# A change to a kernel

A Trainium2 kernel in Tile for eight cores. Each change is traced through the code before it is run; then its result is given, and at the end why.

## The inputs

From the reference program:

~~~python
D_MODEL = 1024
BATCH = 1
SEQ = 1024
DEPTH = 1
NSA_HEADS = 8
NSA_KV_GROUPS = 2
NSA_HEAD_DIM = 64
CMP_LEN = 32
CMP_STRIDE = 16
CMP_HIDDEN = 128
SLC_LEN = 64
N_SELECT = 16
WINDOW = 512
Q_BLOCK = 128
FORCE_SCORE = 1e4
HGRN_HEADS = 4
HGRN_KEY_DIM = 128
HGRN_VAL_DIM = 128
HGRN_CHUNK = 64
D_FF = -(-8 * D_MODEL // (3 * 256)) * 256
RMS_EPS = 1e-6
NSA_WIDTH = NSA_HEADS * NSA_HEAD_DIM
NSA_KV_WIDTH = NSA_KV_GROUPS * NSA_HEAD_DIM
HGRN_KEY_WIDTH = HGRN_HEADS * HGRN_KEY_DIM
HGRN_VAL_WIDTH = HGRN_HEADS * HGRN_VAL_DIM
MIX_WIDTH = NSA_WIDTH + HGRN_VAL_WIDTH
IN_SIZES = (NSA_WIDTH,) + (NSA_KV_WIDTH,) * 6 + (3 * NSA_HEADS, HGRN_KEY_WIDTH, HGRN_KEY_WIDTH, HGRN_VAL_WIDTH, HGRN_VAL_WIDTH)
IN_WIDTH = sum(IN_SIZES)
kernel_name = 'nsa_hgrn2_hybrid_layer'
_drawn_inputs = setup_float32
def setup_float32(seed: int = 0) -> dict:
    key = jax.random.key(0)
    k = jax.random.split(key, 17)
    f32 = jnp.float32
    dh = NSA_HEAD_DIM
    def nrm(kk, shape, scale):
        return jax.random.normal(kk, shape, f32) * scale
    return {
        'x': nrm(k[0], (BATCH, SEQ, D_MODEL), 1.0),
        'norm_mix': 1.0 + nrm(k[1], (DEPTH, D_MODEL), 0.02),
        'w_in': nrm(k[2], (DEPTH, D_MODEL, IN_WIDTH), D_MODEL ** -0.5),
        'q_norm': 1.0 + nrm(k[3], (DEPTH, dh), 0.02),
        'k_norm': 1.0 + nrm(k[4], (DEPTH, 3, dh), 0.02),
        'cmp_pos_k': nrm(k[5], (DEPTH, CMP_LEN, dh), 0.5),
        'cmp_pos_v': nrm(k[6], (DEPTH, CMP_LEN, dh), 0.5),
        'cmp_k_w1': nrm(k[7], (DEPTH, CMP_LEN * dh, CMP_HIDDEN), (CMP_LEN * dh) ** -0.5),
        'cmp_k_w2': nrm(k[8], (DEPTH, CMP_HIDDEN, dh), CMP_HIDDEN ** -0.5),
        'cmp_v_w1': nrm(k[9], (DEPTH, CMP_LEN * dh, CMP_HIDDEN), (CMP_LEN * dh) ** -0.5),
        'cmp_v_w2': nrm(k[10], (DEPTH, CMP_HIDDEN, dh), CMP_HIDDEN ** -0.5),
        'hgrn_lb_logits': nrm(k[11], (DEPTH + 1, HGRN_KEY_WIDTH), 0.5),
        'hgrn_o_norm': 1.0 + nrm(k[12], (DEPTH, HGRN_VAL_DIM), 0.02),
        'w_out': nrm(k[13], (DEPTH, MIX_WIDTH, D_MODEL), MIX_WIDTH ** -0.5),
        'norm_ffn': 1.0 + nrm(k[14], (DEPTH, D_MODEL), 0.02),
        'w_gate_up': nrm(k[15], (DEPTH, D_MODEL, 2 * D_FF), D_MODEL ** -0.5),
        'w_down': nrm(k[16], (DEPTH, D_FF, D_MODEL), D_FF ** -0.5),
    }
def setup_float32(seed=0):
    import zlib
    import numpy as np
    out = dict(_drawn_inputs(seed))
    spreads = {}
    factors = {'norm_mix': 4.07,
     'q_norm': 8.0,
     'k_norm': 8.0,
     'cmp_pos_k': 2.792,
     'hgrn_o_norm': 7.136,
     'norm_ffn': 13.1,
     'cmp_pos_v': 4.645}
    for name, (base, spread) in spreads.items():
        noise = np.random.default_rng([zlib.crc32(name.encode()), seed]).standard_normal(out[name].shape)
        drawn = base * np.exp(spread * noise) if base else spread * noise
        out[name] = jnp.asarray(drawn.astype(out[name].dtype))
    for name, factor in factors.items():
        out[name] = (out[name] * factor).astype(out[name].dtype)
    return out
def setup_inputs():
    return {k: jnp.asarray(v).astype(jnp.bfloat16) for k, v in setup_float32(0).items()}
~~~

## The kernel

This version passes the check below.

~~~python
import concourse.bass as bass
from concourse import mybir
bf = mybir.dt.bfloat16
f16 = mybir.dt.float16
f32 = mybir.dt.float32
u8 = mybir.dt.uint8
u16 = mybir.dt.uint16
ACT = mybir.ActivationFunctionType
ALU = mybir.AluOpType
AX = mybir.AxisListType
GROUPS = [list(range(8))]
NEG = -1.0e30
EPS = 1e-6
FMIN = 4.5e-5
def input_shard_spec():
    return {
        "x": (None, ("core_a", "core_b", "hbm"), None),
        "hgrn_lb_logits": (None, ("core_a", "core_b")),
        "hgrn_o_norm": (None, "hbm"),
    }
def after(tc, late, early, sync=True):
    cls = mybir.DependencyClass.Sync if sync else mybir.DependencyClass.NoSync
    tc.add_manual_dep(late.ins, early.ins.name, mybir.DependencyInfo(cls, mybir.DependencyReason.DATA), reason="order")
class Pinned:
    def __init__(self, tc, eng):
        self.tc, self.eng = tc, eng
    def __getattr__(self, name):
        f = getattr(self.eng, name)
        return lambda *a, **k: self.tc.keep_in_program_order(f(*a, **k))
def kernel(tc, ins, outs):
    nc = tc.nc
    V, S, G, T, SP = nc.vector, nc.scalar, nc.gpsimd, nc.tensor, nc.sync
    x = ins["x"][0]
    w_in = ins["w_in"][0].rearrange("(k p) n -> p k n", p=128)
    out = outs[0][0]
    wg_cm = tc.sbuf_pool(name="wgu", bufs=1)
    wpool = wg_cm.__enter__()
    pw_cm = tc.sbuf_pool(name="pwo", bufs=1, side="right")
    pw = pw_cm.__enter__()
    pc_cm = tc.sbuf_pool(name="pc", bufs=1)
    pc = pc_cm.__enter__()
    p0_cm = tc.sbuf_pool(name="p0", bufs=1)
    p0 = p0_cm.__enter__()
    p1_cm = tc.sbuf_pool(name="p1", bufs=1)
    p1 = p1_cm.__enter__()
    psA_cm = tc.psum_pool(name="psA", bufs=2)
    psA = psA_cm.__enter__()
    psW_cm = tc.psum_pool(name="psW", bufs=2)
    psW = psW_cm.__enter__()
    psB_cm = tc.psum_pool(name="psB", bufs=2)
    psB = psB_cm.__enter__()
    def pA(shape, dt=f32):
        return psA.tile(shape, dt, name="pa", tag="pa")
    def pB(shape, dt=f32):
        return psB.tile(shape, dt, name="pb", tag="pb")
    def pW(shape, dt=f32):
        return psW.tile(shape, dt, name="pw", tag="pw")
    wgu = wpool.tile([128, 7, 5632], bf, name="wgu")
    wo = pw.tile([128, 8, 1024], bf, name="wo")
    xs = pc.tile([128, 1024], bf, name="xs")
    SP.dma_start(out=xs[:], in_=x[:, :])
    prm = p1.tile([8, 128], bf, name="prm", offset=3072)
    S.dma_start(out=prm[:], in_=ins["norm_mix"][0].rearrange("(k p) -> k p", p=128))
    prm2 = p1.tile([37, 128], bf, name="prm2", offset=3328)
    V.memset(prm2[:], 1.0)
    wkvp = p1.tile([128, 8, 768], bf, name="wkvp", offset=8192)
    for q in range(2):
        SP.dma_start(out=wkvp[:, 4 * q:4 * q + 4, :], in_=w_in[:, 4 * q:4 * q + 4, 512:1280])
    pid = SP.partition_id()
    g4 = pid // 4
    h2 = pid // 2
    def colseg(dst, off, n):
        return SP.dma_start(out=dst, in_=w_in[:, :, bass.ds(off, n)])
    w5 = p1.tile([128, 8, 128], bf, name="w5", offset=0)
    w1t = p1.tile([128, 8, 64], bf, name="w1t", offset=2048)
    w4 = p1.tile([128, 8, 128], bf, name="w4", offset=6144)
    wkv = p1.tile([128, 32, 128], bf, name="wkv", offset=8192)
    wt = p1.tile([128, 8, 132], bf, name="wt", offset=42048)
    kvcT = p1.tile([128, 8, 128], f16, name="kvcT", offset=18432)
    colseg(w1t[:], pid * 64, 64)
    G.dma_start(out=prm2[0:32, 64:128], in_=ins["cmp_pos_k"][0])
    G.dma_start(out=prm2[0:32, 0:64], in_=ins["cmp_pos_v"][0])
    G.dma_start(out=prm2[32:34, :], in_=ins["hgrn_lb_logits"][:, :])
    G.dma_start(out=prm2[34:35, 0:64], in_=ins["q_norm"][:, :])
    G.dma_start(out=prm2[35:36, :].rearrange("o (a d) -> o a d", a=2), in_=ins["k_norm"][:, 1:3, :])
    G.dma_start(out=prm2[36:37, 0:64], in_=ins["k_norm"][0][0:1, :])
    on_b = p0.tile([128, 64], bf, name="on_b")
    nfb = pc.tile([128, 8], bf, name="nfb")
    wk2 = p0.tile([128, 64], bf, name="wk2")
    wv2 = p0.tile([128, 64], bf, name="wv2")
    def mid_loads(gate):
        for d in (
            colseg(w5[:], h2 * 128 + 1816, 128),
            colseg(w4[:], h2 * 128 + 1304, 128),
        ):
            after(tc, d, gate)
    def late_loads(gate):
        ds = [
            SP.dma_start(out=wkv[64:128], in_=ins["cmp_k_w1"][0].rearrange("(l p) h -> p l h", p=64)),
            SP.dma_start(out=wkv[0:64], in_=ins["cmp_v_w1"][0].rearrange("(l p) h -> p l h", p=64)),
            SP.dma_start(out=wk2[:], in_=ins["cmp_k_w2"][0]),
            SP.dma_start(out=wv2[:], in_=ins["cmp_v_w2"][0]),
            colseg(wt[:, :, 0:64], pid * 64 + 2328, 64),
            colseg(wt[:, :, 64:128], pid * 64 + 2840, 64),
            colseg(wt[:, :, 128:131], pid * 3 + 1280, 3),
            SP.dma_start(out=on_b[:], in_=ins["hgrn_o_norm"][:, :].partition_broadcast(128)),
            SP.dma_start(out=nfb[:], in_=ins["norm_ffn"][0].rearrange("(k p) -> p k", p=128)),
        ]
        wov = ins["w_out"][0]
        wgv = ins["w_gate_up"][0].rearrange("(k p) n -> p k n", p=128)
        for k in range(7):
            ds.append(SP.dma_start(out=wgu[:, k, :], in_=wgv[:, k, :]))
            if k == 5:
                ds.append(SP.dma_start(out=wo[:], in_=wov.rearrange("(k p) n -> p k n", p=128)))
        for q, d in enumerate(ds):
            after(tc, d, gate)
            if q:
                after(tc, d, ds[q - 1], False)
    idb = pc.tile([128, 128], bf, name="idb")
    G.memset(idb[:], 1.0)
    G.affine_select(out=idb[:], in_=idb[:], compare_op=ALU.is_equal, fill=0.0, base=0, pattern=[[-1, 128]], channel_multiplier=1)
    idh = p0.tile([128, 128], f16, name="idh")
    G.tensor_copy(idh[:], idb[:])
    epsc = pc.tile([128, 1], f32, name="epsc")
    V.memset(epsc[:], EPS)
    zt = p0.tile([128, 128], bf, name="zt")
    V.memset(zt[:], 0.0)
    def fill(n):
        ps = pW([128, 512])
        for _ in range(n):
            mm = T.matmul(ps[:], lhsT=zt[:], rhs=zt[:].unsqueeze(1).to_broadcast([128, 4, 128]), start=True, stop=True)
        return mm
    fill(9)
    S.preload_act_table_set("natural_log_exp_and_others")
    scr = p0.tile([128, 1024], bf, name="E", tag="E", bufs=5)
    ss = p0.tile([128, 1], f32, name="ss")
    S.activation(scr[:], xs[:], ACT.Square, accum_out=ss[:])
    rx1 = p0.tile([128, 1], f32, name="rx1")
    S.activation(ss[:], ss[:], ACT.Ln, scale=1.0 / 1024, bias=epsc[:])
    rstd = S.activation(rx1[:], ss[:], ACT.Exp, scale=-0.5)
    xh = p0.tile([128, 1024], f16, name="E", tag="E", bufs=5)
    V.tensor_scalar_mul(xh[:], xs[:], rx1[:])
    ptp = pB([128, 8], bf)
    T.transpose(ptp[:], prm[:], idb[0:8, 0:8])
    nmT = pc.tile([128, 8], f32, name="nmT")
    V.tensor_copy(nmT[:], ptp[:])
    xl_ = []
    xT = []
    for a in range(2):
        ptx = pB([128, 4, 128], f16)
        for k in range(4):
            T.transpose(ptx[:, k, :], xh[:, (4 * a + k) * 128:(4 * a + k + 1) * 128], idh[:])
        xl = p0.tile([128, 4, 128], f16, name="E", tag="E", bufs=5)
        V.tensor_tensor(xl[:], ptx[:], nmT[:, 4 * a:4 * a + 4].unsqueeze(2).to_broadcast([128, 4, 128]), ALU.mult)
        xl_.append(xl)
        xT.append(p1.tile([128, 8, 4, 128], f16, name=f"xT{a}", offset=21568 + 8192 * a))
    with tc.collective(replica_groups=GROUPS, shared_outs=[xT[0][:], xT[1][:]], sems=2) as cc:
        incs = []
        for a in range(2):
            incs.append(cc.remote_dma_broadcast_einops(xT[a][:].rearrange("p r k t -> p r (k t)"), xl_[a][:].rearrange("p k t -> p (k t)"), remote_sem=cc.sems[a], repeat="R p f -> S p R f"))
        for a in range(2):
            cc.wait_inc(cc.sems[a], incs[a], acquire=[xT[a][:]])
    mC = p0.tile([128, 128], bf, name="mC")
    V.memset(mC[:], 0.0)
    G.affine_select(out=mC[:], in_=mC[:], compare_op=ALU.is_ge, fill=NEG, base=0, pattern=[[-1, 128]], channel_multiplier=1)
    mE = p0.tile([128, 128], bf, name="mE")
    V.memset(mE[:], 0.0)
    G.affine_select(out=mE[:], in_=mE[:], compare_op=ALU.is_gt, fill=NEG, base=0, pattern=[[1, 128]], channel_multiplier=-1)
    mM = p0.tile([128, 8, 63], bf, name="mM")
    V.memset(mM[:], 0.0)
    G.affine_select(out=mM[:], in_=mM[:], compare_op=ALU.is_ge, fill=NEG, base=-31, pattern=[[128, 8], [-16, 63]], channel_multiplier=1)
    bd = p0.tile([128, 128], bf, name="bd")
    V.memset(bd[:], 0.0)
    V.memset(bd[0:64, 0:64], 1.0)
    V.memset(bd[64:128, 64:128], 1.0)
    mDf = p0.tile([128, 128], f32, name="E", tag="E", bufs=5)
    V.memset(mDf[:], 1.0)
    G.affine_select(out=mDf[:], in_=mDf[:], compare_op=ALU.is_ge, fill=0.0, base=0, pattern=[[1, 128]], channel_multiplier=-1)
    G.affine_select(out=mDf[:], in_=mDf[:], compare_op=ALU.is_ge, fill=0.0, base=0, pattern=[[-16, 8], [0, 16]], channel_multiplier=1)
    mD = p0.tile([128, 128], u8, name="mD")
    G.tensor_copy(mD[:], mDf[:])
    onec = p0.tile([128, 1], f32, name="onec")
    V.memset(onec[:], 1.0)
    qa = p0.tile([128, 1024], f16, name="qa")
    ksa = p0.tile([128, 1024], f16, name="ksa")
    kwa = p0.tile([128, 1024], f16, name="kwa")
    kca = p0.tile([128, 64], f16, name="kca")
    V.memset(qa[64:128, :], 0.0)
    for t, r, n in ((ksa, 0, 1024), (kwa, 1, 1024), (kca, 2, 64)):
        V.memset(t[64:128, :], 1.0)
        G.affine_select(out=t[64:128, :], in_=t[64:128, :], compare_op=ALU.is_equal, fill=0.0, base=-r, pattern=[[0, n]], channel_multiplier=1)
    VV = p0.tile([128, 8, 3, 65], bf, name="VV")
    V.memset(VV[:, :, :, 64:65], 1.0)
    vca = p0.tile([64, 65], bf, name="vca")
    V.memset(vca[:, 64:65], 1.0)
    pkv = pA([128, 1024])
    for k in range(8):
        for lo, hi in ((0, 512), (512, 768)):
            kvm = T.matmul(pkv[:, lo:hi], lhsT=xl_[k // 4][:, k % 4, :], rhs=wkvp[:, k, lo:hi], start=(k == 0), stop=(k == 7))
        if k == 4:
            kvmm = kvm
    kv = pkv[:, 0:768].rearrange("p (b g d) -> p b g d", b=6, g=2)
    ksw = kv[:, 2:6:2]
    sk = p0.tile([128, 2, 2, 64], f32, name="z", tag="z", bufs=3)
    S.activation(sk[:], ksw, ACT.Square)
    rk4 = p0.tile([128, 2, 2], f32, name="rk4")
    V.tensor_reduce(rk4[:], sk[:], axis=AX.X, op=ALU.add)
    S.activation(rk4[:], rk4[:], ACT.Ln, scale=1.0 / 64, bias=epsc[:])
    rstd = S.activation(rk4[:], rk4[:], ACT.Exp, scale=-0.5)
    kn = p1.tile([128, 2, 256], f16, name="kn", offset=20480)
    V.tensor_tensor(kn[:, :, 0:128].rearrange("p g (b d) -> p b g d", b=2), ksw, rk4[:].unsqueeze(3).to_broadcast([128, 2, 2, 64]), ALU.mult)
    S.activation(kn[:, :, 128:192], kv[:, 1], ACT.Copy)
    S.activation(kn[:, :, 192:256], kv[:, 0], ACT.Copy)
    ptp = pB([128, 37], bf)
    T.transpose(ptp[:], prm2[:], idb[0:37, 0:37])
    prT = p0.tile([128, 37], f32, name="prT")
    V.tensor_copy(prT[:], ptp[:])
    pos = p0.tile([128, 32], bf, name="pos")
    V.tensor_copy(pos[:], ptp[:, 0:32])
    V.tensor_scalar_mul(prT[0:64, 34:35], prT[0:64, 34:35], 0.125)
    gn1 = prT[0:64, 34:35]
    gn2 = prT[:, 35:36]
    gn0 = prT[0:64, 36:37]
    pk1 = p0.tile([128, 2, 4, 256], f16, name="z", tag="z", bufs=3)
    pk2 = p0.tile([128, 2, 4, 128], f16, name="E", tag="E", bufs=5)
    V.tensor_copy(pk1[:, :, 0, 128:192].bitcast(bf), kv[:, 3])
    V.tensor_copy(pk1[:, :, 0, 192:256].bitcast(bf), kv[:, 5])
    Tk = Pinned(tc, T)
    pf_ = pW([128, 512])
    for _ in range(8):
        Tk.matmul(pf_[:], lhsT=zt[:], rhs=zt[:].unsqueeze(1).to_broadcast([128, 4, 128]), start=True, stop=True)
    ptk = pB([128, 4, 128], f16)
    for g in range(2):
        for e in range(2):
            tr = Tk.transpose(ptk[:, g * 2 + e, :], kn[:, g, e * 128:(e + 1) * 128], idh[:])
    V.tensor_scalar_mul(pk1[:, :, 0, 0:128], ptk[:, 0:4:2, :], gn2)
    S.activation(pk2[:, :, 0, :], ptk[:, 1:4:2, :], ACT.Copy)
    for g in range(2):
        V.tensor_copy(pk1[:, g, 1:4, :], pk1[:, g, 0:1, :].to_broadcast([128, 3, 256]))
        V.tensor_copy(pk2[:, g, 1:4, :], pk2[:, g, 0:1, :].to_broadcast([128, 3, 128]))
    rk1 = p1.tile([128, 8, 256], f16, name="rk1", offset=37952)
    with tc.collective(replica_groups=GROUPS, shared_outs=[rk1[:], kvcT[:]], sems=2) as cc:
        i1 = cc.remote_dma_broadcast_einops(rk1[:].bitcast(u16), pk1[:].rearrange("p g q f -> p (g q) f").bitcast(u16), remote_sem=cc.sems[0], rearrange="R p S f -> S p R f")
        i2 = cc.remote_dma_broadcast_einops(kvcT[:], pk2[:].rearrange("p g q f -> p (g q) f"), remote_sem=cc.sems[1], rearrange="R p S f -> S p R f")
        cc.wait_inc(cc.sems[0], i1, acquire=[rk1[:]])
        cc.wait_inc(cc.sems[1], i2, acquire=[kvcT[:]])
    G.tensor_copy(ksa[0:64, :].rearrange("p (r t) -> p r t", r=8), rk1[0:64, :, 0:128])
    G.tensor_copy(kwa[0:64, :].rearrange("p (r t) -> p r t", r=8), rk1[64:128, :, 0:128])
    vcopy = G.tensor_copy(VV[:, :, 0:2, 0:64], rk1[:, :, 128:256].bitcast(bf).rearrange("p r (b d) -> p r b d", b=2))
    def xr(k, hh):
        return xT[k // 4][:, hh * 4:hh * 4 + 4, k % 4, :]
    mid_loads(kvmm)
    V, S, T, G = Pinned(tc, V), Pinned(tc, S), Pinned(tc, T), Pinned(tc, G)
    H0, H1 = slice(0, 512), slice(512, 1024)
    def proj_h(ps, w, hh):
        for k in range(8):
            T.matmul(ps[:, hh * 512:(hh + 1) * 512], lhsT=w[:, k, :], rhs=xr(k, hh), start=(k == 0), stop=(k == 7))
    lb = p0.tile([128, 1], f32, name="lb")
    oml = p0.tile([128, 1], f32, name="oml")
    nom = p0.tile([128, 1], f32, name="nom")
    fg = p0.tile([128, 1024], f32, name="fg")
    bx = p0.tile([128, 1025], f32, name="bx")
    b = bx[:, 1:1025]
    kk = p0.tile([128, 1024], bf, name="kk")
    qq = p0.tile([128, 1024], bf, name="qq")
    hq = p1.tile([128, 1024], f32, name="hq", offset=0)
    def ebuf():
        return p0.tile([128, 1024], bf, name="E", tag="E", bufs=5)
    def zbuf():
        return p0.tile([128, 1024], f32, name="z", tag="z", bufs=3)
    V.tensor_tensor(lb[:], prT[:, 33:34], prT[:, 32:33], ALU.subtract)
    V.tensor_scalar_min(lb[:], lb[:], 42.0)
    S.activation(lb[:], lb[:], ACT.Exp)
    V.tensor_scalar_add(lb[:], lb[:], 1.0)
    V.reciprocal(lb[:], lb[:])
    V.tensor_scalar_max(lb[:], lb[:], FMIN)
    V.tensor_scalar(oml[:], lb[:], -1.0, 1.0, op0=ALU.mult, op1=ALU.add)
    V.tensor_scalar_mul(nom[:], oml[:], -1.0)
    G.memset(bx[:, 0:1], 0.0)
    pq = pA([128, 1024])
    for k in range(8):
        for hh in range(2):
            mm = T.matmul(pq[:64, hh * 512:(hh + 1) * 512], lhsT=w1t[:, k, :], rhs=xr(k, hh), start=(k == 0), stop=(k == 7))
        if k == 4:
            late_loads(mm)
    sqt = ebuf()
    S.activation(sqt[:64], pq[:64], ACT.Square)
    tg = p0.tile([128, 1024], f16, name="tg", tag="tg", bufs=1)
    V.tensor_scalar_mul(tg[:64], pq[:64], gn1)
    pf = pA([128, 1024])
    proj_h(pf, w5, 0)
    lnt = zbuf()
    for hs in (H0, H1):
        pn = pB([128, 512])
        T.matmul(pn[:64], lhsT=bd[:64, :64], rhs=sqt[:64, hs], start=True, stop=True)
        S.activation(lnt[:64, hs], pn[:64], ACT.Ln, scale=1.0 / 64, bias=epsc[:64])
    V.tensor_scalar_max(fg[:, H0], pf[:, H0], -42.0)
    S.activation(fg[:, H0], fg[:, H0], ACT.Exp, scale=-1.0)
    rt = p0.tile([128, 1024], f16, name="E", tag="E", bufs=5)
    S.activation(rt[:64], lnt[:64], ACT.Exp, scale=-0.5)
    proj_h(pf, w5, 1)
    V.tensor_tensor(qa[0:64, :], tg[0:64, :], rt[0:64, :], ALU.mult)
    V.tensor_scalar_max(fg[:, H1], pf[:, H1], -42.0)
    l1 = zbuf()
    def logs(hs):
        S.activation(l1[:, hs], fg[:, hs], ACT.Ln, bias=1.0)
        S.activation(fg[:, hs], fg[:, hs], ACT.Ln, scale=lb[:], bias=1.0)
    def scan(hh):
        hs = slice(hh * 512, (hh + 1) * 512)
        V.tensor_tensor_scan(out=bx[:, 1 + hh * 512:513 + hh * 512], data0=fg[:, hs], data1=l1[:, hs], initial=bx[:, hh * 512:hh * 512 + 1], op0=ALU.add, op1=ALU.subtract)
    logs(H0)
    S.activation(fg[:, H1], fg[:, H1], ACT.Exp, scale=-1.0)
    scan(0)
    ph = pA([128, 1024])
    proj_h(ph, w4, 0)
    logs(H1)
    V.tensor_scalar_max(hq[:, H0], ph[:, H0], -42.0)
    S.activation(hq[:, H0], hq[:, H0], ACT.Exp, scale=-1.0)
    scan(1)
    sq = ebuf()
    S.activation(l1[:], l1[:], ACT.Exp, scale=-1.0)
    def zsub(view_b, ref, shape_pat, z=None, **kw):
        z = z or zbuf()
        G.tensor_tensor(z[:].rearrange(shape_pat, **kw), view_b, ref, ALU.subtract)
        return z
    b16 = b.rearrange("p (n c) -> p n c", c=16)
    b128 = b.rearrange("p (n c) -> p n c", c=128)
    s128 = bx[:, 0:1024].rearrange("p (n c) -> p n c", c=128)
    z16 = zsub(b16, b16[:, :, 7:8].to_broadcast([128, 64, 16]), "p (n c) -> p n c", c=16)
    z128 = zsub(b128, b128[:, :, 127:128].to_broadcast([128, 8, 128]), "p (n c) -> p n c", c=128)
    hb = p0.tile([128, 2], f32, name="hb")
    hx = p0.tile([128, 2, 63], f32, name="hx")
    phs = [pB([128, 64]), pB([128, 64])]
    rows = [slice(64, 128), slice(0, 64)]
    for l in range(32):
        for u in range(2):
            T.matmul(phs[u][:, 63:64], lhsT=wkv[rows[u], l, :], rhs=pos[rows[u], l:l + 1], start=(l == 0), stop=(l == 31))
    for l in range(32):
        for u in range(2):
            T.matmul(phs[u][:, 0:63], lhsT=wkv[rows[u], l, :], rhs=kvcT[rows[u]].rearrange("p r t -> p (r t)")[:, l:l + 993:16], start=(l == 0), stop=(l == 31))
    for u in range(2):
        V.tensor_copy(hb[:, u:u + 1], phs[u][:, 63:64])
        V.tensor_scalar_add(hx[:, u, :], phs[u][:, 0:63], hb[:, u:u + 1])
    h2t = p0.tile([128, 2, 63], f32, name="h2t")
    V.tensor_tensor(h2t[:], hx[:], hx[:], ALU.mult)
    V.tensor_scalar(h2t[:], h2t[:], 0.044715, 1.0, op0=ALU.mult, op1=ALU.add)
    V.tensor_tensor(h2t[:], h2t[:], hx[:], ALU.mult)
    V.tensor_scalar_max(h2t[:], h2t[:], -26.0)
    S.activation(h2t[:], h2t[:], ACT.Exp, scale=-1.5957691216057308)
    S.activation(h2t[:], h2t[:], ACT.Ln, bias=1.0)
    S.activation(h2t[:], h2t[:], ACT.Exp, scale=-1.0)
    e16p = ebuf()
    S.activation(e16p[:], z16[:], ACT.Exp)
    V.tensor_scalar(kk[:], l1[:], nom[:], oml[:], op0=ALU.mult, op1=ALU.add)
    sg = p0.tile([128, 8, 67], f32, name="sg")
    hg = p0.tile([128, 8, 67], f32, name="hg")
    sgg = p0.tile([128, 8, 64], bf, name="sgg")
    def values(c0):
        n = min(3, 8 - c0)
        pt = pB([128, 3, 131])
        for i in range(n):
            for k in range(8):
                T.matmul(pt[:, i, :], lhsT=xT[k // 4][:, c0 + i, k % 4, :], rhs=wt[:, k, 0:131], start=(k == 0), stop=(k == 7))
        return pt[:, 0:n, :], c0, n
    def values_out(pt, c0, n):
        S.activation(VV[:, c0:c0 + n, 2, 0:64], pt[:, :, 0:64], ACT.Copy)
        S.activation(hg[:, c0:c0 + n, :], pt[:, :, 64:131], ACT.Copy)
    maxm = p0.tile([128, 8, 3], f32, name="maxm")
    negm = p0.tile([128, 8, 3], f16, name="negm")
    def rm_sel(i):
        q = qa[:, i * 128:(i + 1) * 128]
        ps = pA([128, 1024]) if i >= 4 else pW([128, 512])
        nk = (i + 1) * 128
        for lo in range(0, nk, 512):
            hi = min(nk, lo + 512)
            T.matmul(ps[:, lo:hi], lhsT=q, rhs=ksa[:, lo:hi], start=True, stop=(hi != nk))
        T.matmul(ps[:, nk - 128:nk], lhsT=idb[:], rhs=mC[:], start=False, stop=True)
        V.tensor_reduce(maxm[:, i, 0:1], ps[:, 0:nk], axis=AX.X, op=ALU.max)
    def rm_win(i):
        q = qa[:, i * 128:(i + 1) * 128]
        nk = (i + 1) * 128
        ps = pA([128, 1024]) if i >= 4 else pW([128, 512])
        k0 = max(0, i - 4) * 128
        nw = nk - k0
        for lo in range(0, nw, 512):
            hi = min(nw, lo + 512)
            T.matmul(ps[:, lo:hi], lhsT=q, rhs=kwa[:, k0 + lo:k0 + hi], start=True, stop=False)
            if lo == 0 and i >= 4:
                T.matmul(ps[:, 0:128], lhsT=idb[:], rhs=mE[:], start=False, stop=(hi != nw))
            if hi == nw:
                T.matmul(ps[:, nw - 128:nw], lhsT=idb[:], rhs=mC[:], start=False, stop=True)
        V.tensor_reduce(maxm[:, i, 1:2], ps[:, 0:nw], axis=AX.X, op=ALU.max)
    def finish_max(g, *between):
        i = 4 * g
        pcm = pB([128, 4, 63])
        for ii in range(4):
            T.matmul(pcm[:, ii, :], lhsT=qa[:, (i + ii) * 128:(i + ii + 1) * 128], rhs=kca[:, 0:63], start=True, stop=False)
            T.matmul(pcm[:, ii, :], lhsT=idb[:], rhs=mM[:, i + ii, :], start=False, stop=True)
        ncm = p0.tile([128, 4], f32, name="ncm", tag="ncm", bufs=2)
        V.tensor_reduce(ncm[:], pcm[:], axis=AX.X, op=ALU.max)
        V.tensor_scalar_max(maxm[:, 4 * g:4 * g + 4, 2], ncm[:], -60000.0)
        V.tensor_scalar_mul(negm[:, 4 * g:4 * g + 4, :], maxm[:, 4 * g:4 * g + 4, :], -1.0)
        for f in between:
            f()
        pm = pB([128, 512])
        for i in range(4):
            T.matmul(pm[64:67, i * 128:(i + 1) * 128], lhsT=negm[:, 4 * g + i, :], rhs=idh[:], start=True, stop=True)
        V.tensor_copy(qa[64:67, g * 512:(g + 1) * 512], pm[64:67, :])
    def warm(n):
        ps = pW([128, 512])
        for _ in range(n):
            T.matmul(ps[:], lhsT=zt[:], rhs=zt[:].unsqueeze(1).to_broadcast([128, 4, 128]), start=True, stop=True)
    rm_sel(0)
    rm_win(0)
    proj_h(ph, w4, 1)
    V.tensor_scalar_max(hq[:, H1], ph[:, H1], -42.0)
    rm_sel(1)
    rm_win(1)
    v0 = values(0)
    S.activation(hq[:, H1], hq[:, H1], ACT.Exp, scale=-1.0)
    values_out(*v0)
    gl = p0.tile([128, 2, 63], f16, name="gl")
    V.tensor_tensor(gl[:], hx[:], h2t[:], ALU.mult)
    pk = pB([128, 2, 64])
    T.matmul(pk[:64, 0, 0:63], lhsT=wk2[:], rhs=gl[:, 0, :], start=True, stop=True)
    T.matmul(pk[:63, 1, :], lhsT=gl[:, 1, :], rhs=wv2[:], start=True, stop=True)
    ksq = p0.tile([64, 63], bf, name="ksq")
    S.activation(ksq[:], pk[:64, 0, 0:63], ACT.Square)
    kg = p0.tile([64, 63], f32, name="kg")
    V.tensor_scalar_mul(kg[:], pk[:64, 0, 0:63], gn0)
    V.tensor_copy(vca[0:63, 0:64], pk[:63, 1, :])
    rm_sel(2)
    rm_win(2)
    pn = pB([128, 64])
    T.matmul(pn[:64, 0:63], lhsT=bd[0:64, 0:64], rhs=ksq[:], start=True, stop=True)
    kl = p0.tile([64, 63], f32, name="kl")
    S.activation(hq[:], hq[:], ACT.Ln, bias=1.0)
    S.activation(kl[:], pn[:64, 0:63], ACT.Ln, scale=1.0 / 64, bias=epsc[:64])
    S.activation(kl[:], kl[:], ACT.Exp, scale=-0.5)
    v1 = values(3)
    S.activation(sq[:], hq[:], ACT.Exp, scale=-1.0)
    V.tensor_tensor(kca[0:64, 0:63], kg[:], kl[:], ALU.mult)
    rm_sel(3)
    rm_win(3)
    values_out(*v1)
    qh = p1.tile([128, 1024], bf, name="qh", offset=0)
    kh = p1.tile([128, 1024], bf, name="kh", offset=2048)
    ke = p1.tile([128, 1024], bf, name="ke", offset=4096)
    qc = p1.tile([128, 1024], bf, name="qc", offset=6144)
    e16m = ebuf()
    S.activation(e16m[:], z16[:], ACT.Exp, scale=-1.0)
    zq = zsub(b128, s128[:, :, 0:1].to_broadcast([128, 8, 128]), "p (n c) -> p n c", z=fg, c=128)
    ek = ebuf()
    S.activation(ek[:], z128[:], ACT.Exp, scale=-1.0)
    finish_max(0, lambda: V.tensor_tensor(qq[:], ph[:], sq[:], ALU.mult))
    eq = ebuf()
    S.activation(eq[:], zq[:], ACT.Exp)
    gd = p0.tile([128, 8], f32, name="gd")
    S.activation(gd[:].unsqueeze(2), zq[:].rearrange("p (n c) -> p n c", c=128)[:, :, 127:128], ACT.Exp)
    mixN = pc.tile([128, 8, 64], bf, name="mixN")
    mixH = pc.tile([128, 8, 66], bf, name="mixH")
    PTc = p0.tile([128, 1024], bf, name="tg", tag="tg", bufs=1)
    pt_off = [37952, 38976, 40000, 41024, 20480] + [21568 + 1024 * q for q in range(12)]
    off = {}
    seen = set()
    bins = [
        [[("s", 0)], [("s", 1), ("s", 3)], [("s", 2), ("w", 2)], [("w", 0)], [("w", 1), ("w", 3)]],
        [[("s", 0)], [("s", 1)], [("s", 2)], [("s", 3)], [("s", 4)], [("s", 5), ("s", 7)], [("s", 6), ("w", 1)],
         [("w", 0), ("w", 2)], [("w", 3)], [("w", 4)], [("w", 5), ("w", 7)], [("w", 6)]],
    ]
    def seg(g, br, j):
        lo = max(4 * g, j)
        hi = 4 * g + 4
        if br == "w":
            hi = min(hi, j + 5)
        return lo, hi
    def bin_scores(g, bi):
        ps = pW([128, 512])
        PT = p1.tile([128, 512], bf, name=f"PT{g}_{bi}", offset=pt_off[g * 5 + bi])
        pos = 0
        for br, j in bins[g][bi]:
            lo, hi = seg(g, br, j)
            n = (hi - lo) * 128
            ka = ksa if br == "s" else kwa
            dg = j >= 4 * g
            ed = br == "w" and hi == j + 5
            T.matmul(ps[:, pos:pos + n], lhsT=ka[:, j * 128:(j + 1) * 128], rhs=qa[:, lo * 128:hi * 128], start=True, stop=not (dg or ed))
            if dg:
                T.matmul(ps[:, pos:pos + 128], lhsT=mC[:], rhs=idb[:], start=False, stop=not ed)
            if ed:
                T.matmul(ps[:, pos + n - 128:pos + n], lhsT=mE[:], rhs=idb[:], start=False, stop=True)
            for i in range(lo, hi):
                off[(br, j, i)] = PT[:, pos + (i - lo) * 128:pos + (i - lo) * 128 + 128]
            pos += n
        S.activation(PT[:, 0:pos], ps[:, 0:pos], ACT.Exp)
    def bin_values(po, g, bi):
        for br, j in bins[g][bi]:
            lo, hi = seg(g, br, j)
            for i in range(lo, hi):
                first = i // 2 not in seen
                seen.add(i // 2)
                T.matmul(acc(po, g, i, 1 if br == "s" else 2), lhsT=off[(br, j, i)], rhs=VV[:, j, 0 if br == "s" else 1, :], start=first, stop=True, skip_group_check=True)
    def cmp_scores(g):
        pcc = pB([128, 512])
        T.matmul(pcc[:63, :], lhsT=kca[:, 0:63], rhs=qa[:, g * 512:(g + 1) * 512], start=True, stop=False)
        for i in range(4):
            T.matmul(pcc[:63, i * 128:(i + 1) * 128], lhsT=mM[:, 4 * g + i, :], rhs=idb[:], start=False, stop=(i == 3))
        S.activation(PTc[0:63, g * 512:(g + 1) * 512], pcc[:63, :], ACT.Exp)
    def cmp_values(po, g):
        for i in range(4 * g, 4 * g + 4):
            T.matmul(acc(po, g, i, 0), lhsT=PTc[0:63, i * 128:(i + 1) * 128], rhs=vca[0:63, :], start=False, stop=True, skip_group_check=True)
    def acc(po, g, i, br):
        o = (i - 4 * g) // 2 * 512 + (i % 2) * 195 + br * 65
        return po[:, o:o + 65]
    def pv_out(g, po):
        v = po[:].rearrange("p (h x) -> p h x", h=2)[:, :, 0:390].rearrange("p h (i b e) -> p h i b e", i=2, b=3)
        cf = p0.tile([128, 2, 2, 3], f32, name="cf", tag="cf", bufs=2)
        om = p0.tile([128, 2, 2, 3, 64], f32, name="om", tag="om", bufs=1)
        V.tensor_scalar_max(cf[:].unsqueeze(4), v[:, :, :, :, 64:65], 1e-30)
        V.reciprocal(cf[:], cf[:])
        V.tensor_tensor(cf[:], cf[:], sg[:, 4 * g:4 * g + 4, 64:67].rearrange("p (h i) b -> p h i b", h=2), ALU.mult)
        def half(h):
            V.tensor_tensor(om[:, h], v[:, h, :, :, 0:64], cf[:, h].unsqueeze(3).to_broadcast([128, 2, 3, 64]), ALU.mult)
            with nc.allow_low_precision(reason="sum of three branches, rounded once for the exchange"):
                V.tensor_reduce(mixN[:, 4 * g + 2 * h:4 * g + 2 * h + 2, :], om[:, h].rearrange("p i b e -> p i e b"), axis=AX.X, op=ALU.add)
        return half
    X, LB = {}, {}
    def level_exp(B):
        n = 512 // B
        bv = b.rearrange("p (n c) -> p n c", c=2 * B)
        z = zsub(bv, bv[:, :, B - 1:B].to_broadcast([128, n, 2 * B]), "p (n c) -> p n c", c=2 * B)
        e = ebuf()
        hv = lambda t: t[:].rearrange("p (n h c) -> p h n c", h=2, c=B)
        S.activation(hv(e)[:, 1], hv(z)[:, 1], ACT.Exp)
        S.activation(hv(e)[:, 0], hv(z)[:, 0], ACT.Exp, scale=-1.0)
        LB[B] = (e, hv)
    def level_mul(B):
        e, hv = LB[B]
        xl = p1.tile([128, 1024], bf, name=f"xl{B}", offset={64: 10240, 32: 12288, 16: 14336}[B])
        V.tensor_tensor(hv(xl)[:, 1], hv(e)[:, 1], hv(qq)[:, 1], ALU.mult)
        V.tensor_tensor(hv(xl)[:, 0], hv(e)[:, 0], hv(kk)[:, 0], ALU.mult)
        X[B] = xl
    rm_sel(4)
    bin_scores(0, 0)
    V.tensor_tensor(qh[:], qq[:], e16p[:], ALU.mult)
    rm_win(4)
    bin_scores(0, 1)
    rm_sel(5)
    level_exp(64)
    bin_scores(0, 2)
    rm_win(5)
    bin_scores(0, 3)
    V.tensor_tensor(kh[:], kk[:], e16m[:], ALU.mult)
    v2 = values(6)
    values_out(*v2)
    rm_sel(6)
    level_exp(32)
    bin_scores(0, 4)
    rm_win(6)
    cmp_scores(0)
    rm_sel(7)
    rm_win(7)
    level_exp(16)
    G.tensor_scalar_max(hg[:], hg[:], -42.0)
    def pv_first():
        warm(4)
        for bi in range(5):
            bin_values(po0, 0, bi)
        cmp_values(po0, 0)
    po0 = pA([128, 1024])
    finish_max(1, pv_first)
    warm(2)
    S.activation(sg[:], hg[:], ACT.Exp, scale=-1.0)
    S.activation(sg[:], sg[:], ACT.Ln, bias=1.0)
    S.activation(sg[:], sg[:], ACT.Exp, scale=-1.0)
    G.tensor_tensor(sgg[:], hg[:, :, 0:64], sg[:, :, 0:64], ALU.mult)
    G.tensor_tensor(sgg[:], sgg[:], on_b[:].unsqueeze(1).to_broadcast([128, 8, 64]), ALU.mult)
    V.tensor_tensor(ke[:], kk[:], ek[:], ALU.mult)
    bin_scores(1, 0)
    bin_scores(1, 1)
    level_mul(64)
    level_mul(32)
    pkt = pB([128, 8, 128], bf)
    for c in range(8):
        T.transpose(pkt[:, c, :], ke[:, c * 128:(c + 1) * 128], idb[:])
    ket = p1.tile([128, 8, 128], bf, name="ket", offset=8192)
    V.tensor_copy(ket[:], pkt[:])
    level_mul(16)
    V.tensor_tensor(qc[:], qq[:], eq[:], ALU.mult)
    bin_scores(1, 2)
    po1 = pA([128, 1024])
    bin_values(po1, 1, 0)
    bin_scores(1, 3)
    bin_values(po1, 1, 1)
    bin_scores(1, 4)
    pr = pB([128, 8, 64])
    for c in range(7):
        T.matmul(pr[:, c, :], lhsT=ket[:, c, :], rhs=VV[:, c, 2, 0:64], start=True, stop=True)
    st = p0.tile([128, 8, 64], f32, name="st")
    sb = p0.tile([128, 8, 64], bf, name="sb")
    V.tensor_copy(st[:, 1, :], pr[:, 0, :])
    for c in range(1, 7):
        V.scalar_tensor_tensor(st[:, c + 1, :], st[:, c, :], gd[:, c:c + 1], pr[:, c, :], op0=ALU.mult, op1=ALU.add)
    G.tensor_copy(sb[:, 1:8, :], st[:, 1:8, :])
    half = pv_out(0, po0)
    half(0)
    half(1)
    at = ebuf()
    def quad_levels(hh):
        pl = pB([128, 4, 128])
        T.matmul(pl[:], lhsT=zt[:], rhs=zt[:].unsqueeze(1).to_broadcast([128, 4, 128]), start=True, stop=False, skip_group_check=True)
        return pl
    def quad_chunk(pl, c):
        for B in (64, 32, 16):
            for s0 in range(0, 128, 2 * B):
                T.matmul(pl[s0:s0 + B, c % 4, s0 + B:s0 + 2 * B], lhsT=X[B][:, c * 128 + s0:c * 128 + s0 + B],
                         rhs=X[B][:, c * 128 + s0 + B:c * 128 + s0 + 2 * B], start=False, stop=True, skip_group_check=True)
    def quad_diag(hh, pl):
        ah = at[:].rearrange("p (c t) -> p c t", c=8)[:, 4 * hh:4 * hh + 4, :]
        S.activation(ah, pl[:], ACT.Copy)
        pd = pB([128, 4, 128])
        for c in range(4 * hh, 4 * hh + 4):
            T.matmul(pd[:, c % 4, :], lhsT=kh[:, c * 128:(c + 1) * 128], rhs=qh[:, c * 128:(c + 1) * 128], start=True, stop=True)
        V.copy_predicated(ah, mD[:].unsqueeze(1).to_broadcast([128, 4, 128]), pd[:])
    pl = quad_levels(0)
    quad_chunk(pl, 0)
    bin_values(po1, 1, 2)
    bin_scores(1, 5)
    quad_chunk(pl, 1)
    bin_values(po1, 1, 3)
    bin_scores(1, 6)
    quad_chunk(pl, 2)
    quad_chunk(pl, 3)
    quad_diag(0, pl)
    bin_values(po1, 1, 4)
    bin_scores(1, 7)
    pl = quad_levels(1)
    quad_chunk(pl, 4)
    quad_chunk(pl, 5)
    bin_values(po1, 1, 5)
    bin_scores(1, 8)
    quad_chunk(pl, 6)
    quad_chunk(pl, 7)
    quad_diag(1, pl)
    cmp_scores(1)
    bin_values(po1, 1, 6)
    bin_scores(1, 9)
    bin_values(po1, 1, 7)
    bin_scores(1, 10)
    bin_values(po1, 1, 8)
    bin_scores(1, 11)
    bin_values(po1, 1, 9)
    cmp_values(po1, 1)
    for bi in (10, 11):
        bin_values(po1, 1, bi)
    half = pv_out(1, po1)
    poh = pB([128, 8, 64])
    for c in range(8):
        T.matmul(poh[:, c, :], lhsT=at[:, c * 128:(c + 1) * 128], rhs=VV[:, c, 2, 0:64], start=True, stop=(c == 0))
        if c:
            T.matmul(poh[:, c, :], lhsT=qc[:, c * 128:(c + 1) * 128], rhs=sb[:, c, :], start=False, stop=True)
    osq = p0.tile([128, 8, 64], f32, name="z", tag="z", bufs=3)
    S.activation(osq[:], poh[:], ACT.Square)
    V.tensor_tensor(mixH[:, :, 0:64], poh[:], sgg[:], ALU.mult)
    half(0)
    V.tensor_reduce(mixH[:, :, 64:66].bitcast(f32), osq[:], axis=AX.X, op=ALU.add)
    half(1)
    warm(8)
    for src in (mixH[:, :, 0:64], mixN[:]):
        ps = pW([128, 512])
        for _ in range(6):
            T.matmul(ps[:], lhsT=zt[:], rhs=src, start=True, stop=True)
    V, S, G, T = nc.vector, nc.scalar, nc.gpsimd, nc.tensor
    rxN = pc.tile([128, 8, 64], bf, name="rxN")
    rxH = pc.tile([128, 8, 66], bf, name="rxH")
    with tc.collective(replica_groups=GROUPS, shared_outs=[rxH[:]], sems=1) as cc:
        inc = cc.remote_dma_broadcast_einops(rxH[:].bitcast(u16), mixH[:].bitcast(u16), remote_sem=cc.sems[0], rearrange="R p S f -> S p R f")
        cc.wait_inc(cc.sems[0], inc, acquire=[rxH[:]])
    with tc.collective(replica_groups=GROUPS, shared_outs=[rxN[:]], sems=1) as cc:
        inc = cc.remote_dma_broadcast_einops(rxN[:], mixN[:], remote_sem=cc.sems[0], rearrange="R p S f -> S p R f")
        cc.wait_inc(cc.sems[0], inc, acquire=[rxN[:]])
    V, S, T, G = Pinned(tc, V), Pinned(tc, S), Pinned(tc, T), Pinned(tc, G)
    px2 = [pW([128, 512]), pW([128, 512])]
    for hh in range(2):
        T.matmul(px2[hh][:, 0:512], lhsT=idb[:], rhs=xs[:, hh * 512:(hh + 1) * 512], start=True, stop=False)
    def mix_t(src):
        pt = pB([128, 4, 128], bf)
        for j in range(4):
            T.transpose(pt[:, j, :], src[:, j * 128:(j + 1) * 128], idb[:])
        mT = pc.tile([128, 4, 128], bf, name="mT", tag="mT", bufs=2)
        V.tensor_copy(mT[:], pt[:])
        return mT
    def out_proj(mT, k0, last):
        for hh in range(2):
            for j in range(4):
                T.matmul(px2[hh][:, 0:512], lhsT=mT[:, j, :], rhs=wo[:, k0 + j, hh * 512:(hh + 1) * 512], start=False, stop=(last and j == 3))
    s4 = pc.tile([128, 4], f32, name="s4")
    sv = rxH[:, :, 64:66].bitcast(f32).rearrange("p (h e) o -> p h (e o)", e=2)
    V.tensor_tensor(s4[:].unsqueeze(2), sv[:, :, 0:1], sv[:, :, 1:2], ALU.add)
    S.activation(s4[:], s4[:], ACT.Ln, scale=1.0 / 128, bias=epsc[:])
    r4 = pc.tile([128, 4], f32, name="r4")
    S.activation(r4[:], s4[:], ACT.Exp, scale=-0.5)
    mn = pc.tile([128, 8, 64], bf, name="mn")
    mnop = V.tensor_tensor(mn[:].rearrange("p (h e) f -> p h e f", e=2), rxH[:, :, 0:64].rearrange("p (h e) f -> p h e f", e=2),
                           r4[:].unsqueeze(2).unsqueeze(3).to_broadcast([128, 4, 2, 64]), ALU.mult)
    mTh = mix_t(mn[:].rearrange("p r f -> p (r f)"))
    mTn = mix_t(rxN[:].rearrange("p r f -> p (r f)"))
    out_proj(mTh, 4, False)
    out_proj(mTn, 0, True)
    p1_cm.__exit__(None, None, None)
    p0_cm.__exit__(None, None, None)
    p3_cm = tc.sbuf_pool(name="p3", bufs=1, reuse_waits="tile")
    p3 = p3_cm.__enter__()
    wg7 = p3.tile([128, 5632], bf, name="wg7")
    after(tc, SP.dma_start(out=wg7[:], in_=ins["w_gate_up"][0][896:1024, :]), mnop)
    x2b = p3.tile([128, 1024], bf, name="x2b")
    x2 = p3.tile([128, 1024], f32, name="x2")
    hT = p3.tile([128, 8, 128], bf, name="hT")
    sc2 = p3.tile([128, 1024], bf, name="sc2")
    ss2 = p3.tile([128, 2], f32, name="ss2")
    def h_t(hh):
        pt = pB([128, 4, 128], bf)
        for k in range(4):
            T.transpose(pt[:, k, :], x2b[:, hh * 512 + k * 128:hh * 512 + (k + 1) * 128], idb[:])
        V.tensor_tensor(hT[:, 4 * hh:4 * hh + 4, :], pt[:], nfb[:, 4 * hh:4 * hh + 4].unsqueeze(2).to_broadcast([128, 4, 128]), ALU.mult)
    V.tensor_copy(x2b[:, H0], px2[0][:, 0:512])
    S.activation(x2b[:, H1], px2[1][:, 0:512], ACT.Copy)
    h_t(0)
    h_t(1)
    for hh, hs in enumerate((H0, H1)):
        S.activation(sc2[:, hs], px2[hh][:, 0:512], ACT.Square, accum_out=ss2[:, hh:hh + 1])
    for hh, hs in enumerate((H0, H1)):
        V.tensor_copy(x2[:, hs], px2[hh][:, 0:512])
    V, S, G, T = nc.vector, nc.scalar, nc.gpsimd, nc.tensor
    sst = p3.tile([128, 1], f32, name="sst")
    V.tensor_tensor(sst[:], ss2[:, 0:1], ss2[:, 1:2], ALU.add)
    rs2 = p3.tile([128, 1], f32, name="rs2")
    S.activation(rs2[:], sst[:], ACT.Ln, scale=1.0 / 1024, bias=epsc[:])
    ex = S.activation(rs2[:], rs2[:], ACT.Exp, scale=-0.5)
    pre = S.preload_act_table(ACT.Silu)
    if pre is not None:
        after(tc, pre, ex, False)
    wd = p3.tile([128, 22, 1024], bf, name="wd")
    wdv = ins["w_down"][0].rearrange("(k p) n -> p k n", p=128)
    for q in range(0, 22, 4):
        after(tc, SP.dma_start(out=wd[:, q:min(22, q + 4), :], in_=wdv[:, q:min(22, q + 4), :]), mnop)
    aT = p3.tile([128, 22, 128], bf, name="aT")
    for c in range(6):
        n = 512 if c < 5 else 256
        ps = pA([128, 2, 512])
        for u in range(2):
            for k in range(8):
                T.matmul(ps[:, u, 0:n], lhsT=hT[:, k, :], rhs=(wgu[:, k, :] if k < 7 else wg7[:])[:, u * 2816 + c * 512:u * 2816 + c * 512 + n], start=(k == 0), stop=(k == 7))
        sl = p3.tile([128, 512], bf, name="sl", tag="sl", bufs=2)
        S.activation(sl[:, 0:n], ps[:, 0, 0:n], ACT.Silu, scale=rs2[:])
        ac = p3.tile([128, 512], bf, name="ac", tag="ac", bufs=2)
        V.scalar_tensor_tensor(ac[:, 0:n], ps[:, 1, 0:n], rs2[:], sl[:, 0:n], op0=ALU.mult, op1=ALU.mult)
        pt = pB([128, 4, 128], bf)
        for q in range(n // 128):
            T.transpose(pt[:, q, :], ac[:, q * 128:(q + 1) * 128], idb[:])
        V.tensor_copy(aT[:, c * 4:c * 4 + n // 128, :], pt[:, 0:n // 128, :])
    parts = ((0, 256), (256, 256), (512, 256), (768, 256))
    evs = [p3.tile([128, 8, w], bf, name=f"ev{q}") for q, (c0, w) in enumerate(parts)]
    with tc.collective(replica_groups=GROUPS, shared_outs=[ev[:] for ev in evs], sems=len(parts)) as cc:
        incs = []
        for q, (c0, w) in enumerate(parts):
            qs = slice(c0, c0 + w)
            pdn = pB([128, w])
            for k in range(22):
                T.matmul(pdn[:], lhsT=aT[:, k, :], rhs=wd[:, k, qs], start=(k == 0), stop=(k == 21))
            ob = p3.tile([128, w], bf, name=f"ob{q}")
            V.tensor_tensor(ob[:], pdn[:], x2[:, qs], ALU.add)
            incs.append(cc.remote_dma_broadcast_einops(evs[q][:], ob[:], remote_sem=cc.sems[q], repeat="R p f -> S p R f"))
        for q in range(len(parts)):
            cc.wait_inc(cc.sems[q], incs[q], acquire=[evs[q][:]])
    for q, (c0, w) in enumerate(parts):
        SP.dma_start(out=out[:, c0:c0 + w].rearrange("(r p) f -> p r f", p=128), in_=evs[q][:])
    p3_cm.__exit__(None, None, None)
    pw_cm.__exit__(None, None, None)
    psB_cm.__exit__(None, None, None)
    psW_cm.__exit__(None, None, None)
    psA_cm.__exit__(None, None, None)
    pc_cm.__exit__(None, None, None)
    wg_cm.__exit__(None, None, None)
~~~

## The check

Each version is built for the chip and then run in the instruction-level simulator with its race detector on. The run must end, and the outputs must be finite and agree with the reference within bounds. A version can fail by a data race, a semaphore race, a deadlock, NaN or inf, wrong values, a read of memory that it has not written, or a refusal by the build. The simulator fills memory that was never written with NaN and refuses most reads of bytes that still belong to an earlier tile. Tile gives a tile its slot at its first write; tiles of one tag take their slots in the order in which the code first writes them, while other ready work may be reordered; a deadlock over slots is found when the kernel is built.

## Change 1, to the kernel above

~~~diff
--- before.py
+++ after.py
@@ -276,7 +276,7 @@
     V.tensor_scalar_max(lb[:], lb[:], FMIN)
     V.tensor_scalar(oml[:], lb[:], -1.0, 1.0, op0=ALU.mult, op1=ALU.add)
     V.tensor_scalar_mul(nom[:], oml[:], -1.0)
-    G.memset(bx[:, 0:1], 0.0)
+    V.memset(bx[:, 0:1], 0.0)
     pq = pA([128, 1024])
     for k in range(8):
         for hh in range(2):
@@ -452,7 +452,8 @@
     zq = zsub(b128, s128[:, :, 0:1].to_broadcast([128, 8, 128]), "p (n c) -> p n c", z=fg, c=128)
     ek = ebuf()
     S.activation(ek[:], z128[:], ACT.Exp, scale=-1.0)
-    finish_max(0, lambda: V.tensor_tensor(qq[:], ph[:], sq[:], ALU.mult))
+    finish_max(0)
+    V.tensor_tensor(qq[:], ph[:], sq[:], ALU.mult)
     eq = ebuf()
     S.activation(eq[:], zq[:], ACT.Exp)
     gd = p0.tile([128, 8], f32, name="gd")
@@ -519,8 +520,11 @@
         V.tensor_scalar_max(cf[:].unsqueeze(4), v[:, :, :, :, 64:65], 1e-30)
         V.reciprocal(cf[:], cf[:])
         V.tensor_tensor(cf[:], cf[:], sg[:, 4 * g:4 * g + 4, 64:67].rearrange("p (h i) b -> p h i b", h=2), ALU.mult)
-        def half(h):
-            V.tensor_tensor(om[:, h], v[:, h, :, :, 0:64], cf[:, h].unsqueeze(3).to_broadcast([128, 2, 3, 64]), ALU.mult)
+        def half(h, part=None):
+            if part != 1:
+                V.tensor_tensor(om[:, h], v[:, h, :, :, 0:64], cf[:, h].unsqueeze(3).to_broadcast([128, 2, 3, 64]), ALU.mult)
+            if part == 0:
+                return
             with nc.allow_low_precision(reason="sum of three branches, rounded once for the exchange"):
                 V.tensor_reduce(mixN[:, 4 * g + 2 * h:4 * g + 2 * h + 2, :], om[:, h].rearrange("p i b e -> p i e b"), axis=AX.X, op=ALU.add)
         return half
@@ -542,7 +546,6 @@
         X[B] = xl
     rm_sel(4)
     bin_scores(0, 0)
-    V.tensor_tensor(qh[:], qq[:], e16p[:], ALU.mult)
     rm_win(4)
     bin_scores(0, 1)
     rm_sel(5)
@@ -550,9 +553,6 @@
     bin_scores(0, 2)
     rm_win(5)
     bin_scores(0, 3)
-    V.tensor_tensor(kh[:], kk[:], e16m[:], ALU.mult)
-    v2 = values(6)
-    values_out(*v2)
     rm_sel(6)
     level_exp(32)
     bin_scores(0, 4)
@@ -561,20 +561,15 @@
     rm_sel(7)
     rm_win(7)
     level_exp(16)
-    G.tensor_scalar_max(hg[:], hg[:], -42.0)
     def pv_first():
-        warm(4)
+        values_out(*values(6))
+        G.tensor_scalar_max(hg[:], hg[:], -42.0)
         for bi in range(5):
             bin_values(po0, 0, bi)
         cmp_values(po0, 0)
     po0 = pA([128, 1024])
     finish_max(1, pv_first)
     warm(2)
-    S.activation(sg[:], hg[:], ACT.Exp, scale=-1.0)
-    S.activation(sg[:], sg[:], ACT.Ln, bias=1.0)
-    S.activation(sg[:], sg[:], ACT.Exp, scale=-1.0)
-    G.tensor_tensor(sgg[:], hg[:, :, 0:64], sg[:, :, 0:64], ALU.mult)
-    G.tensor_tensor(sgg[:], sgg[:], on_b[:].unsqueeze(1).to_broadcast([128, 8, 64]), ALU.mult)
     V.tensor_tensor(ke[:], kk[:], ek[:], ALU.mult)
     bin_scores(1, 0)
     bin_scores(1, 1)
@@ -587,7 +582,14 @@
     V.tensor_copy(ket[:], pkt[:])
     level_mul(16)
     V.tensor_tensor(qc[:], qq[:], eq[:], ALU.mult)
+    V.tensor_tensor(qh[:], qq[:], e16p[:], ALU.mult)
+    V.tensor_tensor(kh[:], kk[:], e16m[:], ALU.mult)
     bin_scores(1, 2)
+    S.activation(sg[:], hg[:], ACT.Exp, scale=-1.0)
+    S.activation(sg[:], sg[:], ACT.Ln, bias=1.0)
+    S.activation(sg[:], sg[:], ACT.Exp, scale=-1.0)
+    G.tensor_tensor(sgg[:], hg[:, :, 0:64], sg[:, :, 0:64], ALU.mult)
+    G.tensor_tensor(sgg[:], sgg[:], on_b[:].unsqueeze(1).to_broadcast([128, 8, 64]), ALU.mult)
     po1 = pA([128, 1024])
     bin_values(po1, 1, 0)
     bin_scores(1, 3)
@@ -617,10 +619,10 @@
                          rhs=X[B][:, c * 128 + s0 + B:c * 128 + s0 + 2 * B], start=False, stop=True, skip_group_check=True)
     def quad_diag(hh, pl):
         ah = at[:].rearrange("p (c t) -> p c t", c=8)[:, 4 * hh:4 * hh + 4, :]
-        S.activation(ah, pl[:], ACT.Copy)
         pd = pB([128, 4, 128])
         for c in range(4 * hh, 4 * hh + 4):
             T.matmul(pd[:, c % 4, :], lhsT=kh[:, c * 128:(c + 1) * 128], rhs=qh[:, c * 128:(c + 1) * 128], start=True, stop=True)
+        S.activation(ah, pl[:], ACT.Copy)
         V.copy_predicated(ah, mD[:].unsqueeze(1).to_broadcast([128, 4, 128]), pd[:])
     pl = quad_levels(0)
     quad_chunk(pl, 0)
@@ -660,16 +662,18 @@
         if c:
             T.matmul(poh[:, c, :], lhsT=qc[:, c * 128:(c + 1) * 128], rhs=sb[:, c, :], start=False, stop=True)
     osq = p0.tile([128, 8, 64], f32, name="z", tag="z", bufs=3)
+    V.tensor_tensor(mixH[:, :, 0:64], poh[:], sgg[:], ALU.mult)
     S.activation(osq[:], poh[:], ACT.Square)
-    V.tensor_tensor(mixH[:, :, 0:64], poh[:], sgg[:], ALU.mult)
-    half(0)
+    half(0, 0)
     V.tensor_reduce(mixH[:, :, 64:66].bitcast(f32), osq[:], axis=AX.X, op=ALU.add)
+    half(0, 1)
     half(1)
     warm(8)
-    for src in (mixH[:, :, 0:64], mixN[:]):
-        ps = pW([128, 512])
-        for _ in range(6):
-            T.matmul(ps[:], lhsT=zt[:], rhs=src, start=True, stop=True)
+    px2 = [pW([128, 512]), pW([128, 512])]
+    for hh in range(2):
+        for src in (mixH[:, :, 0:64], mixH[:, :, 0:64], mixN[:]) + (() if hh else (mixN[:],)):
+            T.matmul(px2[hh][:, 0:512], lhsT=zt[:], rhs=src, start=True, stop=True)
+        T.matmul(px2[hh][:, 0:512], lhsT=idb[:], rhs=xs[:, hh * 512:(hh + 1) * 512], start=True, stop=False)
     V, S, G, T = nc.vector, nc.scalar, nc.gpsimd, nc.tensor
     rxN = pc.tile([128, 8, 64], bf, name="rxN")
     rxH = pc.tile([128, 8, 66], bf, name="rxH")
@@ -680,9 +684,6 @@
         inc = cc.remote_dma_broadcast_einops(rxN[:], mixN[:], remote_sem=cc.sems[0], rearrange="R p S f -> S p R f")
         cc.wait_inc(cc.sems[0], inc, acquire=[rxN[:]])
     V, S, T, G = Pinned(tc, V), Pinned(tc, S), Pinned(tc, T), Pinned(tc, G)
-    px2 = [pW([128, 512]), pW([128, 512])]
-    for hh in range(2):
-        T.matmul(px2[hh][:, 0:512], lhsT=idb[:], rhs=xs[:, hh * 512:(hh + 1) * 512], start=True, stop=False)
     def mix_t(src):
         pt = pB([128, 4, 128], bf)
         for j in range(4):
~~~

### Trace

1. The hunks in order.
 - (a) `bx[:, 0:1]` is zeroed by V instead of G.
 - (b) The `qq` product moves from inside `finish_max(0, …)` to after it.
 - (c) `half` gains a `part` argument.
 - (d) The `qh` product leaves its place after `bin_scores(0, 0)`.
 - (e) The `kh` product and `values(6)`/`values_out` leave their place after `bin_scores(0, 3)`.
 - (f) `pv_first` loses `warm(4)` and gains `values_out(*values(6))` and the `hg` clamp.
 - (g) The `sg`/`sgg` chain moves after `bin_scores(1, 2)`, and `qh`, `kh` are now written just before that call.
 - (h) In `quad_diag` the copy of `pl` follows the `pd` matmuls.
 - (i) The tail reorders `mixH`, `osq`, `half(0, 0)`, `half(0, 1)`.
 - (j) `px2` is allocated before the exchange, takes warm-up matmuls and then the `xs` matmul; the later allocation is removed.

2. Hunk (a). The column is one fp32 in SBUF, legal on V. Its first reader is `scan(0)`, with `initial=bx[:, 0:1]`, also on V and later in the pinned order. The Trainium skill's VectorE page warns that a same-engine read after write is not safe without a semaphore; Tile tracks the overlap and emits the wait. G reads of `s128` come after the scans. Closed.

3. Hunk (b). Who reads `qq` early? The `level_mul` calls, `qc` and `qh`, all later. `qq` reads `ph` (tag pa) and `sq`. Which pa allocations come next? `rm_sel(4)` takes the next one. The pa order is pkv, pq, pf, ph, then rm_sel(4), rm_win(4), and so on, with two slots. rm_sel(4) takes pf's slot and rm_win(4) takes ph's. `qq` is issued before both on V, so the release of `ph` waits on nothing later. Inside `finish_max(0)`, `pcm` and `pm` are pb tiles, and V copies `pm` before `qq`. No reverse dependence exists.

4. E buffers (tag E, five slots). Does moving `qh`, `kh` past later `ebuf()` calls starve them? The sequence from the projection is sqt, rt, sq, e16p, e16m, ek, eq, e(64), e(32), e(16), at. Earlier ones are scr, xh, xl0, xl1, mDf, pk2. Numbering: scr 1, xh 2, xl0 3, xl1 4, mDf 5, pk2 6, sqt 7, rt 8, sq 9, e16p 10, e16m 11, ek 12, eq 13, e64 14, e32 15, e16 16, at 17.
 - Live tiles when e64 is written: e16p, e16m, ek, eq plus e64 make five. It needs sq (9) released, and `qq` precedes it.
 - e32 (15) needs a sixth slot: one of e16p, e16m, ek, eq or e64 must be free.

5. In the old code, `qh` (which frees e16p) came before `level_exp(64)`, and `kh` (which frees e16m) before `level_exp(32)`. Then e64 used sq's slot, e32 used e16p's and e16 used e16m's.
 In the new code the last readers are: e16p in `qh`, after `qc`; e16m in `kh`, after that; ek in `ke`, after `finish_max(1, pv_first)`; eq in `qc`; e64 in `level_mul(64)`. All stand after `level_exp(32)` in program order.

6. Does `S.activation(hv(e)[:, 1], hv(z)[:, 1], ACT.Exp)` of `level_exp(32)` then wait on itself? S is `Pinned`, so its instructions keep program order. The write of e32 waits for a release from e16p, e16m, ek, eq or e64. The earliest is `ke` on V, which follows on V the `negm`/`pm` work of `finish_max(1, …)`.
 - `ke` is pinned on V behind `rm_sel(6)`'s reduce, `rm_win(6)`, `rm_sel(7)`, `rm_win(7)` and `V.tensor_copy(qa[64:67, …], pm[64:67, :])`.
 - That copy needs `pm`, matmuls on T behind `pv_first`.
 - T's `bin_values(po0, 0, 4)` needs PT0_4, which `bin_scores(0, 4)` writes by `S.activation(PT[:, 0:pos], …)`.
 - `bin_scores(0, 4)` stands after `level_exp(32)` on S.

7. The cycle is: e32 on S → slot released by `ke` on V → `pm` copy on V → `pm` matmuls on T → `bin_values(po0, 0, 4)` on T → PT0_4 on S → e32 on S.
 Could the count of slots break it? The tiles of tag E are declared `bufs=5` everywhere, and the slot is given at first write. Recount at e32: e16p, e16m, ek, eq, e64 have all been written, since their writes precede it on S, and none has been read for the last time. e64's last reader `level_mul(64)` is behind `ke` on V. Five of five are held.

8. Could `ke` run early? It needs `kk` and `ek`, both ready, but V is `Pinned` through `keep_in_program_order`, and pinning stays until `V, S, G, T = nc.vector, …` after the tail. Independently, the cycle needs S and T pinned, and both are. Could padding or a dead tile give a sixth slot? Every `ebuf()` has the same tag and bufs; the f16 and f32 tiles fit within the same five. No.

9. Tag z (three slots) for completeness. `level_exp` allocates zbuf after lnt, l1, z16, z128. z16's last reader is e16m, z128's is ek; both precede. Closed.

10. Hunk (f). `values(6)` takes a pb tile while `pcm` is done; `pm` comes after it, and `values_out` on S frees `pt`. `VV` chunks 6 and 7 of index 2 are read first in `pr` and `poh`, later. The `hg` clamp on G precedes the `sg` chain. Po0 is opened before `finish_max(1)` without pa contention beyond rm_sel(7) and rm_win(7). Removing `warm(4)` drops only a scratch pw tile.

11. Hunk (g). `sg` is read by `pv_out(0, po0)`, later. `kh`'s offset 2048 and `qh`'s offset 0 overlap `hq`, whose last use is `sq`'s Exp; nothing else claims those bytes between. Closed apart from step 7.

12. Hunk (h). `pl` and `pd` hold two pb slots, and `pd` takes the other buffer; the copy then follows on S, with no third pb tile first. Closed.

13. Hunks (i) and (j). `osq` and `mixH` only read `poh`. `half(0, 1)` reads `om[:, 0]` written by `half(0, 0)`; `om[:, 1]` is separate. Px2 tiles take both pw slots after `warm(8)`, each with `start=True`; the final `xs` matmul clears again and rewrites the bank, as the Trainium skill's PSUM page says of `first_mm`. No later pw user appears before the read. `zt` times `mixH[:, :, 0:64]` fits 512 columns. Closed.

14. Weighing: the tag E cycle at `level_exp(32)` holds on every schedule, because S, V and T are all pinned and all five slots are occupied. It is met when the build assigns slots, before any run. No other place shows a fault. The forecast is a deadlock over E's slots.

Verdict before the run: it deadlocks (chance of passing: 3 in 100).

### Result

The version deadlocked.

~~~text
concourse.bass_interp.DeadlockException: Deadlock detected!
Tile E_785 (needed by I-786, InstActivation from kernel.py::29) is waiting for a slot of tag 'E' (without tag= or offset=, a tile's tag is its name) of pool 'p0' (bufs=5); all of that tag's slots are held by E_569, E_695, E_698, E_720, E_757.
If the tiles on a line above must be live at the same time, raise bufs= for their tag or give some of them another tag.
Core 0, ins I-787, InstActivation from kernel.py::29 deadlocked waiting for instruction I-786, InstActivation from kernel.py::29 to start in instruction I-787
Core 0, ins I-794, InstActivation from kernel.py::29 deadlocked waiting for instruction I-787, InstActivation from kernel.py::29 to start in instruction I-794
Core 0, ins I-857, InstTensorScalarPtr from kernel.py::29 deadlocked waiting for instruction I-856, InstActivation from
~~~

## Trying a fix

Steps 4 to 7 found this fault: `E_785` is likely e32, needed by I-786 in `level_exp(32)`, and the holders E_569, E_695, E_698, E_720 and E_757 are likely e16p, e16m, ek, eq and e64. Building e16m and ek inside `kh` and `ke` supplies the two missing places.

~~~diff
--- before.py
+++ after.py
@@ -448,9 +448,7 @@
     ke = p1.tile([128, 1024], bf, name="ke", offset=4096)
     qc = p1.tile([128, 1024], bf, name="qc", offset=6144)
-    e16m = ebuf()
-    S.activation(e16m[:], z16[:], ACT.Exp, scale=-1.0)
+    S.activation(kh[:], z16[:], ACT.Exp, scale=-1.0)
     zq = zsub(b128, s128[:, :, 0:1].to_broadcast([128, 8, 128]), "p (n c) -> p n c", z=fg, c=128)
-    ek = ebuf()
-    S.activation(ek[:], z128[:], ACT.Exp, scale=-1.0)
+    S.activation(ke[:], z128[:], ACT.Exp, scale=-1.0)
     finish_max(0)
     V.tensor_tensor(qq[:], ph[:], sq[:], ALU.mult)
@@ -571,5 +569,5 @@
     finish_max(1, pv_first)
     warm(2)
-    V.tensor_tensor(ke[:], kk[:], ek[:], ALU.mult)
+    V.tensor_tensor(ke[:], kk[:], ke[:], ALU.mult)
     bin_scores(1, 0)
     bin_scores(1, 1)
@@ -584,5 +582,5 @@
     V.tensor_tensor(qc[:], qq[:], eq[:], ALU.mult)
     V.tensor_tensor(qh[:], qq[:], e16p[:], ALU.mult)
-    V.tensor_tensor(kh[:], kk[:], e16m[:], ALU.mult)
+    V.tensor_tensor(kh[:], kk[:], kh[:], ALU.mult)
     bin_scores(1, 2)
     S.activation(sg[:], hg[:], ACT.Exp, scale=-1.0)
~~~

At `level_exp(16)` tag E then holds e16p, eq, e64, e32 and e16, exactly five, and `sq` is freed by `qq`. `kh` takes bytes 2048 to 4096 after the last read of `hq`; `ke` takes 4096 to 6144, which no earlier tile uses. Both products are elementwise in place with one dtype. No space is added. The remaining risk is a second fault in the moved `values(6)` or the `px2` matmuls, hidden so far; it weighs little. Chance of passing: 88 in 100.

The patched version passed the check.

The run confirms that the build and the check pass once `e16m` and `ek` leave tag `E`, and it shows no second fault. The patched version was not run on a chip.

The patch cures the fault and gives up no part of the change; only bytes of `p1` that stood free are taken earlier. Neither half was run alone, so the need for both is not proven. By reading, one may be enough: if only `e16m` moves, `ke` frees `ek` for the level-16 tile, and if only `ek` moves, `level_mul(64)` frees `e64`, and neither release waits for anything on S behind the first write of `e16`. The same could be done for `eq` in `qc`.

## Why change 1 failed

Deciding rule, from the code and the check's text: a tile of a full tag can be written first only once a holder's last use, read or write, is past, and that use must not stand, through data waits and engines kept in program order, behind the write.

Before the change, `qh` stood before `level_exp(64)` and `kh` before `level_exp(32)`. They freed `e16p` and `e16m` on V without waiting for anything on S behind those calls.

On a chip. The build stops while the instructions are being ordered, so no program exists and nothing reaches a chip.

The trace in hindsight. Step 7 decided it, resting on the live tiles of steps 4 and 5 and the path of step 6.

Step 4 is false in "sq 9, e16p 10": slots go by first write, and `S.activation(e16p[:], z16[:], ACT.Exp)` precedes `S.activation(sq[:], hq[:], ACT.Exp, scale=-1.0)`, so in that numbering `e16p` is 9 and `sq` is 10. The verdict is unaffected, since `qq` frees `sq` without waiting for the level-64 tile.

The message settles the doubt of step 8 about a sixth slot. Steps 9 to 13 named no second fault, and the patched version, which keeps those hunks, passes.

To carry over. When the last read of a tile from a shared tag is moved later, recount the tag's live tiles at each following first write, and check whether every instruction that could release a slot stands, through data waits or the pinned engines, behind that write.
